# Hybrid transformer block: decayed recurrence, sink attention, gated feed-forward, final norm

A Trainium2 kernel in raw Bass, and a series of changes to it. Each change is traced through the code, then its result is given.

The kernel runs one block over 1024 tokens as a chain of `nc.Block()` sections, each giving the engines it uses their own instruction streams. The linear layers of `w_in`, `w_out`, `w_gate_up` and `w_down` go through `Layer`: weight columns are loaded into two slots, split into a high and a low part by the scalar and vector engines, and multiplied by the tensor engine in three products per chunk. `Jobs` assigns each result to one of eight PSUM banks; `claim` and `emptied` wait on `free`, `result` waits on `full`, and `done` and `read` attach the increments to the producing and consuming instructions. `Order` makes an engine wait for its own previous instruction to finish. Further named semaphores such as `s_shift`, `s_sgo`, `s_prod5` and `s_hl7` guard SBUF buffers that are reused from turn to turn.

## The inputs

The reference program's inputs, by name, type and shape:

~~~text
x: float32 [1, 1024, 1024]
norm_mix_g: float32 [1, 1024]
w_in: float32 [1, 1024, 2560]
mu_shift: float32 [1, 1792]
w0: float32 [1, 512]
w_up: float32 [1, 64, 512]
a0: float32 [1, 512]
a_up: float32 [1, 64, 512]
g_up: float32 [1, 128, 512]
k_k: float32 [1, 512]
k_a: float32 [1, 512]
r_k: float32 [1, 8, 64]
gn_g: float32 [1, 512]
gn_b: float32 [1, 512]
sinks: float32 [1, 8]
w_out: float32 [1, 1024, 1024]
norm_ffn_g: float32 [1, 1024]
w_gate_up: float32 [1, 1024, 5632]
w_down: float32 [1, 2816, 1024]
norm_final_g: float32 [1024]
~~~

## The kernel

This version passes the check below. Parts that the changes do not touch are left out, as marked.

~~~python
from contextlib import ExitStack
import numpy as np
import concourse.bass as bass
from concourse import mybir
ALU = mybir.AluOpType
ACT = mybir.ActivationFunctionType
AX_X = mybir.AxisListType.X
F32 = mybir.dt.float32
F32R = mybir.dt.float32r
U32 = mybir.dt.uint32
P = 128
T = 1024
D = 1024
NT = T // P
KD = D // P
HD = 64
H = 8
NP = H // 2
W = H * HD
NRW = 14
NAT = 6
NIN = NRW + NAT
FF = 2816
HALF = 512
GROUPS = [6, 6, 5, 5]
BAND = 192
DECAY = float(np.exp(-0.5))
EPS = 1e-6
GN_EPS = 64e-5
L2_EPS = 1e-12
NEG = -1e30
LEVELS = [1, 2, 4, 8, 16, 32, 64]
# ... lines 33 to 60 left out
def hybrid_block(nc, x, norm_mix_g, w_in, mu_shift, w0, w_up, a0, a_up, g_up, k_k, k_a, r_k, gn_g, gn_b,
                 sinks, w_out, norm_ffn_g, w_gate_up, w_down, norm_final_g, consts, bias_in, out):
    root = ExitStack()
    def sem(name):
        return root.enter_context(nc.semaphore(name))
    BASE = (nc.sbuf_base + 31) // 32 * 32
    K = 1024
# ... lines 68 to 73 left out
    sg_dram = nc.dram_tensor("sg_scratch", (T, W), F32, kind="Internal").ap()
    v_dram = nc.dram_tensor("v_scratch", (T, W), F32, kind="Internal").ap()
    with root:
        bank = [root.enter_context(nc.psum_tensor(f"bank{b}", [P, HALF], F32)) for b in range(8)]
        full = [sem(f"bank_full{b}") for b in range(8)]
        free = [sem(f"bank_free{b}") for b in range(8)]
        class Jobs:
# ... lines 81 to 93 left out
            def claim(self, pe, job, t):
                b = self.bank_of[job]
                pe.wait_ge(free[b], self.before(job, t))
                return bank[b]
            def done(self, mm, job):
                mm.then_inc(full[self.bank_of[job]], 1)
            def result(self, eng, job, t):
                b = self.bank_of[job]
                eng.wait_ge(full[b], self.before(job, t) + 1)
                return bank[b]
            def emptied(self, eng, job, t):
                eng.wait_ge(free[self.bank_of[job]], self.before(job, t) + 1)
            def read(self, ins, job):
                ins.then_inc(free[self.bank_of[job]], 1)
        class Order:
            def __init__(self, eng, name):
                self.eng, self.sem, self.n, self.turn, self.per = eng, sem(name), 0, 0, 0
            def __call__(self, ins):
                ins.then_inc(self.sem, 1)
                self.n += 1
                self.eng.wait_ge(self.sem, self.turn + self.n)
            def tile(self, t, per):
                assert self.per in (0, per) and (not self.per or self.n == self.origin + per)
# ... lines 117 to 136 left out
        J = Jobs([("par", 7), ("x00", 0), ("x01", 1), ("x10", 2), ("x11", 3)])
        with nc.Block() as block:
            @block.sync
            def _(sp):
                sp.dma_start(cst[:, :], consts).then_inc(s_cst, 16)
                rows = [(mu_shift, R_MU, NRW), (a0, R_A0, NP), (k_k, R_KK, NP), (k_a, R_KA, NP), (r_k, R_RK, NP),
                        (gn_g, R_GG, NP), (gn_b, R_GB, NP), (norm_mix_g, R_N1, KD), (norm_ffn_g, R_N2, KD)]
                for a, r, n in rows:
                    v = a[0] if len(a.shape) == 2 else a[0].rearrange("h n -> (h n)")
                    sp.dma_start(prow[r:r + n, :], v.rearrange("(j p) -> j p", p=P)).then_inc(s_par, 16)
                for t in range(NT):
                    if t >= 2:
                        sp.wait_ge(s_xs, t - 1)
                    sp.dma_start(xin[:, t % 2, :], x[0, t * P:(t + 1) * P, :]).then_inc(s_x[t % 2], 16)
# ... lines 151 to 165 left out
            def _(pe):
                pe.wait_ge(s_cst, 16)
                pe.wait_ge(s_par, 9 * 16)
                b = J.claim(pe, "par", 0)
                J.done(pe.transpose(b[:, 0:R_END], prow[0:R_END, :], ident[0:R_END, 0:R_END]), "par")
                for t in range(NT):
                    pe.wait_ge(s_xs, t + 1)
                    for g in range(2):
                        b = J.claim(pe, f"x{t % 2}{g}", t // 2)
                        for k in range(4):
                            mm = pe.transpose(b[:, k * P:(k + 1) * P], xs[:, t % 2, (4 * g + k) * P:(4 * g + k + 1) * P],
                                              ident)
                        J.done(mm, f"x{t % 2}{g}")
            @block.vector
            def _(dve):
                dve.memset(small[:, 32:33], EPS).then_inc(s_c0, 1)
                b = J.result(dve, "par", 0)
                J.read(dve.tensor_copy(par[:, :], b[:, 0:R_END]), "par")
                J.emptied(dve, "par", 0)
                for t in range(NT):
                    dve.wait_ge(s_sq, t + 1)
                    dve.reciprocal(small[:, 16 + t:17 + t], small[:, 8 + t:9 + t]).then_inc(s_rs, 1)
                    for g in range(2):
                        b = J.result(dve, f"x{t % 2}{g}", t // 2)
                        ch = slice(4 * g, 4 * g + 4)
                        c = slice(t * P, (t + 1) * P)
                        for k in range(4):
                            gain = par[:, R_N1 + 4 * g + k:R_N1 + 4 * g + k + 1]
                            ins = dve.tensor_scalar(hhi[:, 4 * g + k, c], b[:, k * P:(k + 1) * P], gain, None, ALU.mult)
                        ins.then_inc(s_hh, 1)
                        dve.wait_ge(s_hh, 2 * t + g + 1)
                        for k in range(4):
                            gain = par[:, R_N1 + 4 * g + k:R_N1 + 4 * g + k + 1]
                            ins = dve.scalar_tensor_tensor(hlo[:, 4 * g + k, c], b[:, k * P:(k + 1) * P], gain,
                                                           hhi[:, 4 * g + k, c].bitcast(F32), ALU.mult, ALU.subtract)
                        J.read(ins, f"x{t % 2}{g}")
        J.end(NT // 2)
        Jobs.base[7] -= NT // 2 - 1
        class Layer:
            def __init__(self, tag, view, kt, ring_kb, blocks):
                self.view, self.kt, self.blocks = view, kt, blocks
                self.raw = at(f"{tag}_raw", ring_kb, [P, 2, kt, P])
                self.hi = at(f"{tag}_whi", ring_kb + kt, [P, 2, kt, P], F32R)
                self.lo = at(f"{tag}_wlo", ring_kb + 2 * kt, [P, 2, kt, P], F32R)
                self.landed = [sem(f"{tag}_landed{s}") for s in range(2)]
                self.hi_ready = sem(f"{tag}_hi")
                self.lo_ready = sem(f"{tag}_lo")
                self.J = Jobs([(f"{s}{h}", 2 * s + h) for s in range(2) for h in range(2)])
            def load(self, sp, s, turn, column, rows=0, first=False):
                if not first:
                    sp.wait_ge(self.lo_ready, 2 * turn + (s - 1))
                sp.dma_start(self.raw[:, s, :, :], self.view[:, rows:rows + self.kt, bass.ds(column, P)]
                             ).then_inc(self.landed[s], 16)
            def split_hi(self, act, s, turn, first=False):
                act.wait_ge(self.landed[s], 16 * turn + 16)
                if not first:
                    self.J.result(act, f"{s}1", turn - 1)
                act.activation(self.hi[:, s, :, :], self.raw[:, s, :, :], ACT.Copy).then_inc(self.hi_ready, 1)
            def split_lo(self, dve, s, turn):
                dve.wait_ge(self.hi_ready, 2 * turn + (s + 1))
                dve.tensor_tensor(self.lo[:, s, :, :], self.raw[:, s, :, :], self.hi[:, s, :, :].bitcast(F32),
                                  ALU.subtract).then_inc(self.lo_ready, 1)
            def products(self, pe, s, turn, ahi, alo):
                pe.wait_ge(self.lo_ready, 2 * turn + (s + 1))
                for half in range(2):
                    o = self.J.claim(pe, f"{s}{half}", turn)
                    c = slice(half * HALF, half * HALF + HALF)
                    n, i = 3 * self.kt, 0
                    for k in range(self.kt):
                        for wpart, apart in ((self.hi, ahi), (self.hi, alo), (self.lo, ahi)):
                            mm = pe.matmul(o[:, :], wpart[:, s, k, :], apart[:, k, c], start=i == 0, stop=i == n - 1)
# ... lines 237 to 242 left out
        L = Layer("in", w_in_v, KD, 152, NIN)
        s_shift, s_z, s_praw = sem("s_shift"), sem("s_z"), sem("s_praw")
        nsh = NRW // 2
        with nc.Block() as block:
            @block.sync
            def _(sp):
                for s in range(2):
                    L.load(sp, s, 0, s * P, first=True)
                with sp.Fori(1, NIN // 2) as i:
                    for s in range(2):
                        L.load(sp, s, i, (2 * i + s) * P)
            @block.scalar
            def _(act):
                def to_praw(s, turn, first=False):
                    if not first:
                        act.wait_ge(s_shift, 2 * turn + s)
                    for half in range(2):
                        b = L.J.result(act, f"{s}{half}", turn)
                        ins = act.activation(praw[:, s, 4 + half * HALF:4 + (half + 1) * HALF], b[:, :], ACT.Copy)
                        L.J.read(ins, f"{s}{half}")
                def to_att(s, turn):
                    for half in range(2):
                        b = L.J.result(act, f"{s}{half}", turn)
                        ins = act.activation(att[:, bass.ds((turn - nsh) * 2 + s, 1), half * HALF:(half + 1) * HALF]
                                             .rearrange("p a n -> p (a n)"), b[:, :], ACT.Copy)
# ... lines 268 to 278 left out
                    for s in range(2):
                        to_att(s, i)
                        L.split_hi(act, s, i + 1)
                for s in range(2):
                    to_att(s, NIN // 2 - 1)
            @block.vector
            def _(dve):
                order = Order(dve, "shift_order")
                order(dve.memset(praw[:, :, 0:4], 0.0))
                dve.sem_inc(s_shift, 1)
                def shift(s, turn, dst, mu):
                    dve.wait_ge(s_shift, 2 * turn + (s + 1))
                    L.J.emptied(dve, f"{s}1", turn)
                    order(dve.tensor_tensor(pdif[:, :], praw[:, s, 3:3 + T], praw[:, s, 4:4 + T], ALU.subtract))
                    dve.scalar_tensor_tensor(dst, pdif[:, :], mu, praw[:, s, 4:4 + T], ALU.mult, ALU.add
                                             ).then_inc(s_shift, 1)
                for s in range(2):
                    L.split_lo(dve, s, 0)
                with dve.Fori(0, nsh - 1) as i:
                    order.tile(i, 2)
                    for s in range(2):
                        shift(s, i, rkv[:, bass.ds(2 * i + s, 1), :].rearrange("p a n -> p (a n)"),
                              par[:, bass.ds(2 * i + (s + R_MU), 1)])
                        L.split_lo(dve, s, i + 1)
                order.leave(nsh - 1)
                for s in range(2):
                    shift(s, nsh - 1, wg[:, s, :], par[:, R_MU + 12 + s:R_MU + 13 + s])
                    L.split_lo(dve, s, nsh)
                with dve.Fori(nsh, NIN // 2 - 1) as i:
# ... lines 308 to 310 left out
            def _(pe):
                with pe.Fori(0, NIN // 2) as i:
                    for s in range(2):
                        L.products(pe, s, i, hhi, hlo)
# ... lines 315 to 330 left out
        A = Jobs([("vt0", 0), ("vt1", 1), ("vt2", 2)])
        with nc.Block() as block:
            @block.sync
            def _(sp):
                sp.dma_start(bias[:, :, :], bias_in.rearrange("p (h n) -> p h n", h=H)).then_inc(s_bias, 16)
                sp.dma_start(snk[:, :], sinks.to_broadcast([P, H])).then_inc(s_snk, 16)
                sp.wait_ge(s_zero, 2)
                for e in range(2):
                    for g in range(2):
                        sp.dma_start(kpad[HD * e:HD * e + HD, e, g, HD:], att[HD * g:HD * g + HD, 4, :]).then_inc(s_kp, 16)
            @block.gpsimd
            def _(pool):
                pool.memset(vpad[:, :], 0.0).then_inc(s_zero, 1)
                pool.memset(kpad[:, :, :, :], 0.0).then_inc(s_zero, 1)
                pool.memset(pr[:, :, :], 0.0).then_inc(s_zero, 1)
            @block.scalar
            def _(act):
                act.wait_ge(s_zero, 1)
                act.activation(vpad[:, HD:HD + T], att[:, 5, :], ACT.Copy).then_inc(s_vp, 1)
                for n in range(3):
                    b = A.result(act, f"vt{n}", 0)
                    m = min(4, NT + 1 - 4 * n)
                    A.read(act.activation(vt[:, 4 * n:4 * n + m, :], b[:, 0:m * P], ACT.Copy), f"vt{n}")
            @block.tensor
            def _(pe):
                pe.wait_ge(s_vp, 1)
                for n in range(3):
                    b = A.claim(pe, f"vt{n}", 0)
                    m = min(4, NT + 1 - 4 * n)
                    for j in range(m):
                        mm = pe.transpose(b[:, j * P:(j + 1) * P], vpad[:, (4 * n + j) * P:(4 * n + j + 1) * P], ident)
                    A.done(mm, f"vt{n}")
        A.end(1)
        A = Jobs([(f"sc{p}", p) for p in range(NP)] + [(f"pt{p}", 4 + p) for p in range(NP)] + [("pv", 0)])
        with nc.Block() as block:
# ... lines 366 to 370 left out
            def _(pool):
                def body(t, later):
                    if later:
                        A.result(pool, "pv", t - 1)
                    pool.tensor_copy(qst[:, :, :], att[:, 0:NP, bass.ds(t * P, P)]).then_inc(s_st, 1)
                    pool.tensor_copy(vst[:, :, :], vt[:, bass.ds(t, 2), :]).then_inc(s_st, 1)
                tiles(pool, body)
# ... lines 378 to 408 left out
            def _(dve):
# ... lines 410 to 413 left out
                def body(t, later):
                    order.tile(t, 4)
# ... lines 416 to 426 left out
                    order(dve.tensor_tensor(st8[:, 1, :], st8[:, 0, :], snk[:, :], ALU.max))
                    dve.tensor_tensor(st8[:, 2, :], snk[:, :], st8[:, 1, :], ALU.subtract).then_inc(s_mx, 1)
                    dve.tensor_scalar(st8[:, 3, :], st8[:, 1, :], -1.0, None, ALU.mult).then_inc(s_mx, 1)
                    dve.wait_ge(s_pe, 9 * t + 9)
# ... lines 431 to 457 left out
        ab = at("ab", 72, [P, NP, T])
        lora = at("lora", 88, [P, 4, W])
        sq = at("sq", 96, [P, 2, T])
        tm = at("tm", 104, [P, 2, T])
        sgo = at("sgo", 112, [P, 2, W])
        vo = at("vo", 116, [P, 2, W])
        omka = small[:, 40:40 + NP]
        rT, kT, vT = rkv[:, 0:4, :], rkv[:, 4:8, :], rkv[:, 8:12, :]
        s_lz, s_lora, s_wd, s_gd = sem("s_lz"), sem("s_lora"), sem("s_wd"), sem("s_gd")
        s_sgo, s_sgd, s_vd = sem("s_sgo"), [sem("s_sgd0"), sem("s_sgd1")], [sem("s_vd0"), sem("s_vd1")]
        s_kkr, s_sqr, s_nrm, s_root, s_prod = sem("s_kkr"), sem("s_sqr"), sem("s_nrm"), sem("s_root"), sem("s_prod")
        B = Jobs([(f"{kind}{n}", n) for kind in ("a", "sg", "ss", "bs", "v", "g") for n in range(8)])
        with nc.Block() as block:
            @block.sync
            def _(sp):
                sp.dma_start(lora[:, 2, :], g_up[0]).then_inc(s_lora, 16)
                sp.dma_start(lora[:, 3, :], w0.to_broadcast([P, W])).then_inc(s_lora, 16)
                sp.wait_ge(s_lz, 1)
                sp.dma_start(lora[0:HD, 0, :], w_up[0]).then_inc(s_lora, 16)
                sp.dma_start(lora[HD:P, 1, :], a_up[0]).then_inc(s_lora, 16)
                for n in range(NT):
                    sp.wait_ge(s_sgo, n + 1)
                    sp.dma_start(sg_dram[n * P:(n + 1) * P, :], sgo[:, n % 2, :]).then_inc(s_sgd[n % 2], 16)
                for n in range(NT):
                    B.emptied(sp, f"v{n}", 0)
                    sp.dma_start(v_dram[n * P:(n + 1) * P, :], vo[:, n % 2, :]).then_inc(s_vd[n % 2], 16)
                for n in range(2):
                    sp.wait_ge(s_sgd[n], 16 * NT // 2)
                    sp.wait_ge(s_vd[n], 16 * NT // 2)
            @block.gpsimd
            def _(pool):
                pool.memset(lora[:, 0:2, :], 0.0).then_inc(s_lz, 1)
            @block.tensor
            def _(pe):
# ... lines 492 to 500 left out
                for kind, ready in (("ss", s_sqr), ("bs", s_prod)):
                    src = sq if kind == "ss" else tm
                    for n in range(8):
                        b = B.claim(pe, f"{kind}{n}", 0)
# ... lines 505 to 518 left out
            def _(act):
                act.activation(wg[0:HD, 0, :], wg[0:HD, 0, :], ACT.Tanh).then_inc(s_wd, 1)
                act.activation(wg[:, 1, :], wg[:, 1, :], ACT.Sigmoid).then_inc(s_gd, 1)
                for n in range(8):
                    b = B.result(act, f"a{n}", 0)
                    B.read(act.activation(ab[:, n // 2, (n % 2) * HALF:(n % 2 + 1) * HALF], b[:, :], ACT.Sigmoid,
                                          bias=par[:, R_A0 + n // 2:R_A0 + n // 2 + 1]), f"a{n}")
                for n in range(8):
                    B.emptied(act, f"sg{n}", 0)
                    act.activation(sgo[:, n % 2, :], sgo[:, n % 2, :], ACT.Sigmoid).then_inc(s_sgo, 1)
                for p in range(NP):
                    act.wait_ge(s_kkr, p + 1)
                    if p >= 2:
                        B.result(act, f"ss{2 * p - 3}", 0)
                    act.activation(sq[:, p % 2, :], kkn[:, p, :], ACT.Square).then_inc(s_sqr, 1)
                for p in range(NP):
                    act.wait_ge(s_nrm, 2 * p + 2)
                    act.activation(tm[:, p % 2, :], tm[:, p % 2, :], ACT.Sqrt).then_inc(s_root, 1)
                for n in range(8):
                    b = B.result(act, f"v{n}", 0)
                    if n >= 2:
                        act.wait_ge(s_vd[n % 2], 16 * (n // 2))
                    B.read(act.activation(vo[:, n % 2, :], b[:, :], ACT.Copy), f"v{n}")
            @block.vector
            def _(dve):
                order = Order(dve, "prep_order")
                order(dve.tensor_scalar(omka, par[:, R_KA:R_KA + NP], -1.0, 1.0, ALU.mult, ALU.add))
                for p in range(NP):
                    dve.tensor_scalar(kkn[:, p, :], kT[:, p, :], par[:, R_KK + p:R_KK + p + 1], None, ALU.mult
                                      ).then_inc(s_kkr, 1)
                for n in range(8):
                    b = B.result(dve, f"sg{n}", 0)
                    if n >= 2:
                        dve.wait_ge(s_sgd[n % 2], 16 * (n // 2))
                    ins = dve.tensor_tensor(sgo[:, n % 2, :], b[:, :], lora[:, 3, :], ALU.add)
                    B.read(ins, f"sg{n}")
                for p in range(NP):
                    for h in range(2):
                        n = 2 * p + h
                        b = B.result(dve, f"ss{n}", 0)
                        ins = dve.tensor_scalar(tm[:, p % 2, h * HALF:(h + 1) * HALF], b[:, :], L2_EPS * L2_EPS, None,
                                                ALU.max)
                        B.read(ins, f"ss{n}")
                        B.emptied(dve, f"ss{n}", 0)
                        dve.sem_inc(s_nrm, 1)
                    dve.wait_ge(s_root, p + 1)
                    order(dve.reciprocal(tm[:, p % 2, :], tm[:, p % 2, :]))
                    order(dve.tensor_tensor(kkn[:, p, :], kkn[:, p, :], tm[:, p % 2, :], ALU.mult))
                    order(dve.tensor_scalar(tm[:, p % 2, :], ab[:, p, :], par[:, R_KA + p:R_KA + p + 1],
                                            omka[:, p:p + 1], ALU.mult, ALU.add))
                    order(dve.tensor_tensor(kT[:, p, :], kT[:, p, :], tm[:, p % 2, :], ALU.mult))
                    order(dve.scalar_tensor_tensor(ab[:, p, :], kkn[:, p, :], -1.0, ab[:, p, :], ALU.mult, ALU.mult))
                for p in range(NP):
                    if p >= 2:
                        B.result(dve, f"bs{2 * p - 3}", 0)
                    dve.scalar_tensor_tensor(tm[:, p % 2, :], rT[:, p, :], par[:, R_RK + p:R_RK + p + 1], kT[:, p, :],
                                             ALU.mult, ALU.mult).then_inc(s_prod, 1)
                    for n in (2 * p, 2 * p + 1):
# ... lines 577 to 580 left out
                for n in range(8):
                    p, c = n // 2, slice((n % 2) * HALF, (n % 2 + 1) * HALF)
                    b = B.result(dve, f"g{n}", 0)
                    B.emptied(dve, f"bs{n}", 0)
                    dve.scalar_tensor_tensor(mix[:, p, c], mix[:, p, c], par[:, R_GB + p:R_GB + p + 1], b[:, :],
                                             ALU.add, ALU.mult)
                    B.read(dve.tensor_scalar(vT[:, p, c], b[:, :], par[:, R_GG + p:R_GG + p + 1], None, ALU.mult), f"g{n}")
        B.end(1)
        gT = vT
        apad = at("apad", 88, [P, H, 2, P])
        NB = at("NB", 96, [P, H, 2, P])
        KB = at("KB", 104, [P, H, 2, P])
        X = at("X", 112, [P, H, P])
        XT = at("XT", 116, [P, H, P])
# ... lines 595 to 602 left out
        em, ec, fac, mean, var, rstd, expo = (sm[:, i, :] for i in range(7))
        table = [("cum0", 0), ("cum1", 1)]
        table += [(f"ab{g}", 2 + g) for g in range(4)] + [("kb0", 6), ("kb1", 7), ("kb2", 0), ("kb3", 1)]
        table += [("bt", 2), ("kt", 3), ("x0", 4), ("x1", 5)]
        for n in range(1, 7):
            for g in range(2):
# ... lines 609 to 614 left out
        C = Jobs(table)
        s_z5, s_seen = sem("s_z5"), sem("s_seen")
        (s_sgt, s_vtk, s_e, s_ec, s_prod5, s_pad, s_nbm, s_x1t, s_S, s_oc, s_osq, s_var, s_rstd, s_on) = (
            sem(f"s5_{n}") for n in ("sg", "v", "exp", "ec", "prod", "pad", "mask", "x1t", "S", "oc", "osq", "var",
                                     "rstd", "on"))
        up = cst[:, C_UP:C_UP + 2 * P].bitcast(U32).unsqueeze(1).to_broadcast([P, 2, 2 * P])
        with nc.Block() as block:
            def tiles(eng, body):
                body(0, 0)
                with eng.Fori(1, NT) as t:
                    body(t, 1)
            @block.sync
            def _(sp):
                def body(t, later):
                    if later:
                        C.result(sp, "cum1", t - 1)
                    sp.dma_start(sgt[:, :], sg_dram[bass.ds(t * P, P), :]).then_inc(s_sgt, 16)
                    if later:
                        C.result(sp, "S", t - 1)
                    sp.dma_start(vtk[:, :], v_dram[bass.ds(t * P, P), :]).then_inc(s_vtk, 16)
                tiles(sp, body)
            @block.gpsimd
            def _(pool):
                pool.memset(apad[:, :, :, :], 0.0)
                pool.memset(NB[:, :, :, :], 0.0)
                pool.memset(KB[:, :, :, :], 0.0)
                pool.memset(Sn[:, :, :], 0.0)
                pool.memset(ec, 1.0)
                pool.memset(expo, -0.5).then_inc(s_z5, 1)
                def body(t, later):
                    pool.wait_ge(s_var, t + 1)
                    pool.sem_inc(s_seen, 1)
                    pool.tensor_scalar(rstd, var, 1.0 / HD, GN_EPS, ALU.mult, ALU.add).then_inc(s_rstd, 1)
                    pool.wait_ge(s_rstd, 2 * t + 1)
                    pool.tensor_tensor(rstd, rstd, expo, ALU.pow).then_inc(s_rstd, 1)
                pool.wait_ge(s_z5, 1)
                tiles(pool, body)
            @block.tensor
            def _(pe):
                pe.wait_ge(s_z5, 1)
                def body(t, later):
                    pe.wait_ge(s_sgt, 16 * t + 16)
                    for j in range(2):
                        b = C.claim(pe, f"cum{j}", t)
                        for p in (2 * j, 2 * j + 1):
                            mm = pe.matmul(b[:, (p % 2) * 2 * P:(p % 2 + 1) * 2 * P], sgt[:, p * P:(p + 1) * P],
                                           cst[:, C_CUM:C_CUM + 2 * P], start=p % 2 == 0, stop=p % 2 == 1,
                                           skip_group_check=True)
                        C.done(mm, f"cum{j}")
                    pe.wait_ge(s_pad, 4 * t + 4)
                    pe.wait_ge(s_prod5, 4 * t + 4)
                    for kind, m in (("ab", beta), ("kb", kappa)):
                        for g in range(4):
                            b = C.claim(pe, f"{kind}{g}", t)
                            for h in (2 * g, 2 * g + 1):
                                mm = pe.matmul(b[:, (h % 2) * 2 * P:(h % 2 + 1) * 2 * P], m[:, h // 2, :],
                                               apad[:, h, :, :].rearrange("p a n -> p (a n)"), start=h % 2 == 0,
                                               stop=h % 2 == 1, skip_group_check=True)
                            C.done(mm, f"{kind}{g}")
                    for kind, m in (("bt", beta), ("kt", kappa)):
                        b = C.claim(pe, kind, t)
                        for p in range(NP):
# ... lines 677 to 684 left out
                    for n in range(1, 7):
                        for g in range(2):
                            b = C.claim(pe, f"t{n}{g}", t)
                            C.emptied(pe, f"x{g}" if n == 1 else f"x{n - 1}{g}", t)
                            for j in range(4):
                                h = 4 * g + j
# ... lines 691 to 693 left out
                        for g in range(2):
                            C.emptied(pe, f"t{n}{g}", t)
                            if n > 1:
                                C.emptied(pe, f"y{n - 1}{g}", t)
# ... lines 698 to 713 left out
                    for p in range(NP):
                        pe.matmul(b[:, p * P:(p + 1) * P], alpha[:, p, :], S[:, p, :], start=p == 0, stop=False,
                                  skip_group_check=True)
                    for h in range(H):
                        mm = pe.matmul(b[:, h * HD:(h + 1) * HD], KB[:, h, 0, :], vtk[:, h * HD:(h + 1) * HD], start=False,
                                       stop=h == H - 1, skip_group_check=True)
                    C.done(mm, "R")
                    b = C.claim(pe, "U", t)
                    C.emptied(pe, "R", t)
                    for g in range(2):
                        C.emptied(pe, f"y6{g}", t)
                    for h in range(H):
                        mm = pe.matmul(b[:, h * HD:(h + 1) * HD], XT[:, h, :], rs_[:, h * HD:(h + 1) * HD], start=h == 0,
# ... lines 727 to 729 left out
                    for p in range(NP):
                        pe.matmul(b[:, p * P:(p + 1) * P], rho[:, p, :], S[:, p, :], start=p == 0, stop=False,
                                  skip_group_check=True)
                    for h in range(H):
                        pe.matmul(b[:, h * HD:(h + 1) * HD], KB[:, h, 1, :], vtk[:, h * HD:(h + 1) * HD], start=False,
                                  stop=False, skip_group_check=True)
                    C.emptied(pe, "U", t)
                    for h in range(H):
                        mm = pe.matmul(b[:, h * HD:(h + 1) * HD], NB[:, h, 1, :], us_[:, h * HD:(h + 1) * HD], start=False,
                                       stop=h == H - 1, skip_group_check=True)
                    C.done(mm, "O")
                    b = C.claim(pe, "S", t)
                    C.emptied(pe, "kt", t)
                    for p in range(NP):
                        c = slice(p * P, (p + 1) * P)
                        pe.matmul(b[:, c], kt_[:, c], vtk[:, c], start=p == 0, stop=False, skip_group_check=True)
                    for p in range(NP):
                        c = slice(p * P, (p + 1) * P)
                        mm = pe.matmul(b[:, c], bt[:, c], us_[:, c], start=False, stop=p == NP - 1, skip_group_check=True)
                    C.done(mm, "S")
                    b = C.claim(pe, "ot", t)
                    pe.wait_ge(s_on, t + 1)
# ... lines 752 to 757 left out
            def _(act):
                act.wait_ge(s_z5, 1)
                def body(t, later):
                    if later:
                        C.emptied(act, "ot", t - 1)
                    for j in range(2):
                        b = C.result(act, f"cum{j}", t)
# ... lines 765 to 770 left out
                        C.read(ins, f"cum{j}")
                    act.wait_ge(s_prod5, 4 * t + 2)
                    for i, m in enumerate((alpha, rho)):
                        for e in range(2):
# ... lines 775 to 792 left out
            def _(dve):
                order = Order(dve, "rec_order")
                dve.wait_ge(s_z5, 1)
                def body(t, later):
                    order.tile(t, 5)
                    c = bass.ds(t * P, P)
                    C.emptied(dve, "cum1", t)
                    dve.tensor_tensor(alpha[:, :, :], kkn[:, :, c], eex[:, :, :], ALU.mult).then_inc(s_prod5, 1)
                    dve.tensor_tensor(rho[:, :, :], rT[:, :, c], ein[:, :, :], ALU.mult).then_inc(s_prod5, 1)
                    dve.tensor_tensor(beta[:, :, :], ab[:, :, c], einv[:, :, :], ALU.mult).then_inc(s_prod5, 1)
                    dve.tensor_tensor(kappa[:, :, :], kT[:, :, c], einv[:, :, :], ALU.mult).then_inc(s_prod5, 1)
                    if later:
                        dve.wait_ge(s_ec, t)
# ... lines 806 to 874 left out
            def _(sp):
                for t in range(NT):
                    if t >= 2:
                        X6.result(sp, f"{t % 2}1", t // 2 - 1)
                    sp.dma_start(xtok[:, t % 2, :], x[0, t * P:(t + 1) * P, :]).then_inc(s_xt[t % 2], 16)
            @block.tensor
            def _(pe):
                for t in range(NT):
                    pe.wait_ge(s_xt[t % 2], 16 * (t // 2) + 16)
                    for g in range(2):
                        b = X6.claim(pe, f"{t % 2}{g}", t // 2)
                        for k in range(4):
                            mm = pe.transpose(b[:, k * P:(k + 1) * P],
                                              xtok[:, t % 2, (4 * g + k) * P:(4 * g + k + 1) * P], ident)
                        X6.done(mm, f"{t % 2}{g}")
            @block.scalar
            def _(act):
                for k in range(KD):
                    act.activation(mhi[:, k, :], mix[:, k, :], ACT.Copy).then_inc(s_m, 1)
            @block.vector
            def _(dve):
                for t in range(NT):
                    for g in range(2):
                        b = X6.result(dve, f"{t % 2}{g}", t // 2)
                        X6.read(dve.tensor_copy(x1[:, 4 * g:4 * g + 4, t * P:(t + 1) * P],
                                                b[:, :].rearrange("p (a n) -> p a n", a=4)), f"{t % 2}{g}")
                    dve.wait_ge(s_m, t + 1)
                    dve.tensor_tensor(mlo[:, t, :], mix[:, t, :], mhi[:, t, :].bitcast(F32), ALU.subtract)
        X6.end(NT // 2)
        L = Layer("out", w_out_v, KD, 104, KD)
        with nc.Block() as block:
            @block.sync
            def _(sp):
                for s in range(2):
                    L.load(sp, s, 0, s * P, first=True)
                with sp.Fori(1, KD // 2) as i:
                    for s in range(2):
                        L.load(sp, s, i, (2 * i + s) * P)
            @block.scalar
            def _(act):
                for s in range(2):
                    L.split_hi(act, s, 0, first=True)
                with act.Fori(1, KD // 2) as i:
                    for s in range(2):
                        L.split_hi(act, s, i)
# ... lines 920 to 935 left out
            def _(pe):
                with pe.Fori(0, KD // 2) as i:
                    for s in range(2):
                        L.products(pe, s, i, mhi, mlo)
# ... lines 940 to 947 left out
        with nc.Block() as block:
# ... lines 949 to 962 left out
            def _(pe):
                bs = [N2.claim(pe, f"{half}", 0) for half in range(2)]
                for k in range(KD):
                    pe.wait_ge(s_xsq, k + 1)
                    for half in range(2):
                        mm = pe.matmul(bs[half][:, :], ones, xsq[:, k % 2, half * HALF:(half + 1) * HALF], start=k == 0,
                                       stop=k == KD - 1, skip_group_check=True)
                        if k == KD - 1:
                            N2.done(mm, f"{half}")
                    if k < KD - 1:
                        mm.then_inc(s_kd, 1)
            @block.vector
            def _(dve):
                order = Order(dve, "n2_order")
                for half in range(2):
                    N2.emptied(dve, f"{half}", 0)
                order(dve.reciprocal(rsb[:, :], rsb[:, :]))
                for k in range(KD):
                    order(dve.scalar_tensor_tensor(ht[:, k % 2, :], x1[:, k, :], par[:, R_N2 + k:R_N2 + k + 1],
                                                   rsb[:, :], ALU.mult, ALU.mult))
                    dve.sem_inc(s_ht, 1)
                    dve.wait_ge(s_hh2, k + 1)
                    order(dve.tensor_tensor(h2lo[:, k, :], ht[:, k % 2, :], h2hi[:, k, :].bitcast(F32), ALU.subtract))
        N2.end(1)
        GM = max(GROUPS)
        hidhi, hidlo = at("hidhi", 152, [P, GM, T], F32R), at("hidlo", 152 + 4 * GM, [P, GM, T], F32R)
        sil, hid = at("sil", 128, [P, T]), at("hid", 132, [P, T])
        f0 = 0
        for gi, G in enumerate(GROUPS):
            L = Layer(f"gu{gi}", w_gu_v, KD, 104, 2 * G)
            s_sil, s_hid, s_hh7, s_hl7 = (sem(f"{n}{gi}") for n in ("s_sil", "s_hid", "s_hh7", "s_hl7"))
            with nc.Block() as block:
                @block.sync
                def _(sp):
                    for s in range(2):
                        L.load(sp, s, 0, s * FF + f0 * P, first=True)
                    with sp.Fori(1, G) as i:
                        for s in range(2):
                            L.load(sp, s, i, i * P + (s * FF + f0 * P))
                @block.scalar
                def _(act):
                    def hidden(turn, later):
                        if later:
                            act.wait_ge(s_hid, 2 * turn)
                        for half in range(2):
                            c = slice(half * HALF, (half + 1) * HALF)
                            b = L.J.result(act, f"0{half}", turn)
                            L.J.read(act.activation(sil[:, c], b[:, :], ACT.Silu), f"0{half}")
                        act.wait_ge(s_hid, 2 * turn + 2)
                        act.activation(hidhi[:, bass.ds(turn, 1), :].rearrange("p a n -> p (a n)"), hid[:, :], ACT.Copy
                                       ).then_inc(s_hh7, 1)
                    for s in range(2):
                        L.split_hi(act, s, 0, first=True)
                    for s in range(2):
                        L.split_hi(act, s, 1)
                    hidden(0, 0)
                    with act.Fori(1, G - 1) as i:
                        for s in range(2):
                            L.split_hi(act, s, i + 1)
                        hidden(i, 1)
                    hidden(G - 1, 1)
                @block.vector
                def _(dve):
                    def hidden(turn):
                        dve.wait_ge(s_hl7, turn + 1)
                        for half in range(2):
                            c = slice(half * HALF, (half + 1) * HALF)
                            L.J.emptied(dve, f"0{half}", turn)
                            b = L.J.result(dve, f"1{half}", turn)
                            L.J.read(dve.tensor_tensor(hid[:, c], b[:, :], sil[:, c], ALU.mult), f"1{half}")
                            L.J.emptied(dve, f"1{half}", turn)
                            dve.sem_inc(s_hid, 1)
                        dve.wait_ge(s_hh7, turn + 1)
                        dve.tensor_tensor(hidlo[:, bass.ds(turn, 1), :].rearrange("p a n -> p (a n)"), hid[:, :],
                                          hidhi[:, bass.ds(turn, 1), :].rearrange("p a n -> p (a n)").bitcast(F32),
                                          ALU.subtract).then_inc(s_hl7, 1)
                    dve.sem_inc(s_hl7, 1)
                    for s in range(2):
                        L.split_lo(dve, s, 0)
                    with dve.Fori(0, G - 1) as i:
                        for s in range(2):
                            L.split_lo(dve, s, i + 1)
                        hidden(i)
                    hidden(G - 1)
                @block.tensor
                def _(pe):
                    with pe.Fori(0, G) as i:
                        for s in range(2):
                            L.products(pe, s, i, h2hi, h2lo)
            L.J.end(G)
            L = Layer(f"dn{gi}", w_dn_v, G, 104, KD)
            with nc.Block() as block:
                @block.sync
                def _(sp):
                    for s in range(2):
                        L.load(sp, s, 0, s * P, rows=f0, first=True)
                    with sp.Fori(1, KD // 2) as i:
                        for s in range(2):
                            L.load(sp, s, i, (2 * i + s) * P, rows=f0)
                @block.scalar
                def _(act):
                    for s in range(2):
                        L.split_hi(act, s, 0, first=True)
                    with act.Fori(1, KD // 2) as i:
                        for s in range(2):
                            L.split_hi(act, s, i)
# ... lines 1069 to 1084 left out
                def _(pe):
                    with pe.Fori(0, KD // 2) as i:
                        for s in range(2):
                            L.products(pe, s, i, hidhi, hidlo)
# ... lines 1089 to 1095 left out
        F = Jobs([(f"{t}{g}", 2 * t + g) for t in range(2) for g in range(2)])
        with nc.Block() as block:
            @block.sync
            def _(sp):
                sp.dma_start(gfin[:, :], norm_final_g.unsqueeze(0).to_broadcast([P, D])).then_inc(s_gf, 16)
                for t in range(NT):
                    sp.wait_ge(s_f3, t + 1)
                    sp.dma_start(out[0, t * P:(t + 1) * P, :], fin[:, t % 2, :]).then_inc(s_out[t % 2], 16)
                for n in range(2):
                    sp.wait_ge(s_out[n], 16 * NT // 2)
            @block.tensor
            def _(pe):
                for t in range(NT):
                    for g in range(2):
                        b = F.claim(pe, f"{t % 2}{g}", t // 2)
                        for k in range(4):
                            mm = pe.transpose(b[:, k * P:(k + 1) * P], x1[:, 4 * g + k, t * P:(t + 1) * P], ident)
                        F.done(mm, f"{t % 2}{g}")
# ... lines 1114 to 1130 left out
            def _(dve):
                dve.wait_ge(s_gf, 16)
                for t in range(NT):
                    dve.wait_ge(s_f1, 2 * t + 2)
                    dve.reciprocal(st[:, 2, t:t + 1], st[:, 1, t:t + 1]).then_inc(s_f2, 1)
                    dve.wait_ge(s_f2, t + 1)
                    dve.scalar_tensor_tensor(fin[:, t % 2, :], xo[:, t % 2, :], st[:, 2, t:t + 1], gfin[:, :],
                                             ALU.mult, ALU.mult).then_inc(s_f3, 1)
        F.end(NT // 2)
_INS = ["x", "norm_mix_g", "w_in", "mu_shift", "w0", "w_up", "a0", "a_up", "g_up", "k_k", "k_a", "r_k", "gn_g", "gn_b",
        "sinks", "w_out", "norm_ffn_g", "w_gate_up", "w_down", "norm_final_g"]
def kernel(**inputs):
# ... lines 1143 to 1148 left out
    for name, a in given.items():
        arrays[f"in_{name}"] = a
        args.append(nc.dram_tensor(f"in_{name}", a.shape, mybir.dt.from_np(a.dtype), kind="ExternalInput").ap())
    args.append(nc.dram_tensor("out_0", (1, T, D), F32, kind="ExternalOutput").ap())
# ... lines 1153 to 1156 left out
~~~

## The check

Each version is built for the chip and then run in the instruction-level simulator with its race detector on. The run must end, and the outputs must be finite and agree with the reference within bounds. A version can fail by a data race (a PSUM bank conflict among them), a semaphore race, a deadlock, NaN or inf, wrong values, a read of memory that it has not written, or a refusal by the build. The simulator fills memory that was never written with NaN and refuses most reads of bytes that still belong to an earlier tile.

## Change 1, to the kernel above

This one passes the check and is taken as given; a later change starts from it.

~~~diff
--- before.py
+++ after.py
@@ -285,9 +285,8 @@
             def _(dve):
                 order = Order(dve, "shift_order")
                 order(dve.memset(praw[:, :, 0:4], 0.0))
-                dve.sem_inc(s_shift, 1)
                 def shift(s, turn, dst, mu):
-                    dve.wait_ge(s_shift, 2 * turn + (s + 1))
+                    dve.wait_ge(s_shift, 2 * turn + s)
                     L.J.emptied(dve, f"{s}1", turn)
                     order(dve.tensor_tensor(pdif[:, :], praw[:, s, 3:3 + T], praw[:, s, 4:4 + T], ALU.subtract))
                     dve.scalar_tensor_tensor(dst, pdif[:, :], mu, praw[:, s, 4:4 + T], ALU.mult, ALU.add
~~~

## Change 2, on top of change 1

This one passes the check and is taken as given; some later changes start from it.

~~~diff
--- before.py
+++ after.py
@@ -255,7 +255,7 @@
             def _(act):
                 def to_praw(s, turn, first=False):
                     if not first:
-                        act.wait_ge(s_shift, 2 * turn + s)
+                        act.wait_ge(s_shift, 2 * turn + (s - 1))
                     for half in range(2):
                         b = L.J.result(act, f"{s}{half}", turn)
                         ins = act.activation(praw[:, s, 4 + half * HALF:4 + (half + 1) * HALF], b[:, :], ACT.Copy)
@@ -463,7 +463,7 @@
         omka = small[:, 40:40 + NP]
         rT, kT, vT = rkv[:, 0:4, :], rkv[:, 4:8, :], rkv[:, 8:12, :]
         s_lz, s_lora, s_wd, s_gd = sem("s_lz"), sem("s_lora"), sem("s_wd"), sem("s_gd")
-        s_sgo, s_sgd, s_vd = sem("s_sgo"), [sem("s_sgd0"), sem("s_sgd1")], [sem("s_vd0"), sem("s_vd1")]
+        s_pre, s_sgo, s_sgd, s_vd = sem("s_pre"), sem("s_sgo"), [sem("s_sgd0"), sem("s_sgd1")], [sem("s_vd0"), sem("s_vd1")]
         s_kkr, s_sqr, s_nrm, s_root, s_prod = sem("s_kkr"), sem("s_sqr"), sem("s_nrm"), sem("s_root"), sem("s_prod")
         B = Jobs([(f"{kind}{n}", n) for kind in ("a", "sg", "ss", "bs", "v", "g") for n in range(8)])
         with nc.Block() as block:
@@ -738,7 +738,6 @@
                                        stop=h == H - 1, skip_group_check=True)
                     C.done(mm, "O")
                     b = C.claim(pe, "S", t)
-                    C.emptied(pe, "kt", t)
                     for p in range(NP):
                         c = slice(p * P, (p + 1) * P)
                         pe.matmul(b[:, c], kt_[:, c], vtk[:, c], start=p == 0, stop=False, skip_group_check=True)
~~~

## Change 3, on top of change 2

~~~diff
--- before.py
+++ after.py
@@ -626,7 +626,7 @@
             def _(sp):
                 def body(t, later):
                     if later:
-                        C.result(sp, "cum1", t - 1)
+                        C.emptied(sp, "cum1", t - 1) if False else C.result(sp, "cum1", t - 1)
                     sp.dma_start(sgt[:, :], sg_dram[bass.ds(t * P, P), :]).then_inc(s_sgt, 16)
                     if later:
                         C.result(sp, "S", t - 1)
@@ -738,6 +738,7 @@
                                        stop=h == H - 1, skip_group_check=True)
                     C.done(mm, "O")
                     b = C.claim(pe, "S", t)
+                    C.emptied(pe, "kt", t)
                     for p in range(NP):
                         c = slice(p * P, (p + 1) * P)
                         pe.matmul(b[:, c], kt_[:, c], vtk[:, c], start=p == 0, stop=False, skip_group_check=True)
@@ -1022,7 +1023,7 @@
                 @block.vector
                 def _(dve):
                     def hidden(turn):
-                        dve.wait_ge(s_hl7, turn + 1)
+                        dve.wait_ge(s_hl7, turn)
                         for half in range(2):
                             c = slice(half * HALF, (half + 1) * HALF)
                             L.J.emptied(dve, f"0{half}", turn)
@@ -1034,7 +1035,6 @@
                         dve.tensor_tensor(hidlo[:, bass.ds(turn, 1), :].rearrange("p a n -> p (a n)"), hid[:, :],
                                           hidhi[:, bass.ds(turn, 1), :].rearrange("p a n -> p (a n)").bitcast(F32),
                                           ALU.subtract).then_inc(s_hl7, 1)
-                    dve.sem_inc(s_hl7, 1)
                     for s in range(2):
                         L.split_lo(dve, s, 0)
                     with dve.Fori(0, G - 1) as i:
~~~

The change starts `s_hl7` at zero with its wait lowered to match, restores the `kt` wait before the `S` products, and wraps one `sgt` wait in a constant conditional. Two things are to be checked: whether `hid` is rewritten only after the previous turn's subtraction into `hidlo` has read it, and whether `sgt` is reloaded only after the `cum1` products have read it.

Each turn of `hidden` writes `hid` with two multiplies and ends in the subtraction that reads `hid` and raises `s_hl7` by one. The semaphore starts at zero, so after the subtractions of turns 0 to turn - 1 it stands at exactly `turn`. `dve.wait_ge(s_hl7, turn)` asks for that number: turn 1 needs turn 0's subtraction, and turn 5 of a group of 6 needs all five before it. The scalar engine's copy into `hidhi` has read `hid` too, because each subtraction stands behind `dve.wait_ge(s_hh7, turn + 1)`. The rewrite of `hid` follows both readers.

The condition written into the `sgt` wait is the constant `False`, so Python calls only `C.result(sp, "cum1", t - 1)`. That waits on `full[1]`, which `C.done(mm, f"cum{j}")` raises on the matmul with p = 3. Matmuls complete in program order, so p = 0, 1 and 2 have read `sgt` as well, and the load is issued after them.

The restored `C.emptied(pe, "kt", t)` waits for a bank that the same tile filled earlier, as the kernel above does.

Verdict: it passes the check.

Result: the version passed the check.

## Change 4, on top of change 2

~~~diff
--- before.py
+++ after.py
@@ -524,6 +524,7 @@
                                           bias=par[:, R_A0 + n // 2:R_A0 + n // 2 + 1]), f"a{n}")
                 for n in range(8):
                     B.emptied(act, f"sg{n}", 0)
+                    act.wait_ge(s_pre, n + 1)
                     act.activation(sgo[:, n % 2, :], sgo[:, n % 2, :], ACT.Sigmoid).then_inc(s_sgo, 1)
                 for p in range(NP):
                     act.wait_ge(s_kkr, p + 1)
@@ -551,6 +552,7 @@
                         dve.wait_ge(s_sgd[n % 2], 16 * (n // 2))
                     ins = dve.tensor_tensor(sgo[:, n % 2, :], b[:, :], lora[:, 3, :], ALU.add)
                     B.read(ins, f"sg{n}")
+                    dve.engine_nop().then_inc(s_pre, 1) if False else dve.sem_inc(s_pre, 1)
                 for p in range(NP):
                     for h in range(2):
                         n = 2 * p + h
@@ -626,7 +628,7 @@
             def _(sp):
                 def body(t, later):
                     if later:
-                        C.result(sp, "cum1", t - 1)
+                        C.emptied(sp, "cum1", t - 1) if False else C.result(sp, "cum1", t - 1)
                     sp.dma_start(sgt[:, :], sg_dram[bass.ds(t * P, P), :]).then_inc(s_sgt, 16)
                     if later:
                         C.result(sp, "S", t - 1)
@@ -738,6 +740,7 @@
                                        stop=h == H - 1, skip_group_check=True)
                     C.done(mm, "O")
                     b = C.claim(pe, "S", t)
+                    C.emptied(pe, "kt", t)
                     for p in range(NP):
                         c = slice(p * P, (p + 1) * P)
                         pe.matmul(b[:, c], kt_[:, c], vtk[:, c], start=p == 0, stop=False, skip_group_check=True)
@@ -988,7 +991,7 @@
         f0 = 0
         for gi, G in enumerate(GROUPS):
             L = Layer(f"gu{gi}", w_gu_v, KD, 104, 2 * G)
-            s_sil, s_hid, s_hh7, s_hl7 = (sem(f"{n}{gi}") for n in ("s_sil", "s_hid", "s_hh7", "s_hl7"))
+            s_sil, s_hid, s_hh7 = sem(f"s_sil{gi}"), sem(f"s_hid{gi}"), sem(f"s_hh7{gi}")
             with nc.Block() as block:
                 @block.sync
                 def _(sp):
@@ -1022,7 +1025,6 @@
                 @block.vector
                 def _(dve):
                     def hidden(turn):
-                        dve.wait_ge(s_hl7, turn + 1)
                         for half in range(2):
                             c = slice(half * HALF, (half + 1) * HALF)
                             L.J.emptied(dve, f"0{half}", turn)
@@ -1033,8 +1035,7 @@
                         dve.wait_ge(s_hh7, turn + 1)
                         dve.tensor_tensor(hidlo[:, bass.ds(turn, 1), :].rearrange("p a n -> p (a n)"), hid[:, :],
                                           hidhi[:, bass.ds(turn, 1), :].rearrange("p a n -> p (a n)").bitcast(F32),
-                                          ALU.subtract).then_inc(s_hl7, 1)
-                    dve.sem_inc(s_hl7, 1)
+                                          ALU.subtract)
                     for s in range(2):
                         L.split_lo(dve, s, 0)
                     with dve.Fori(0, G - 1) as i:
~~~

The change adds an `s_pre` handshake around `sgo`, restores the `kt` wait, wraps one `sgt` wait in a constant conditional, and removes `s_hl7` with its wait and increments. Two things are to be checked: whether `s_pre` reaches every count the scalar engine waits for, and whether `hid` is rewritten only after the previous turn's subtraction into `hidlo` has finished reading it.

The line with `if False` evaluates to `dve.sem_inc(s_pre, 1)`, once per n, eight times, and the scalar engine waits for n + 1, at most 8. Addition n >= 2 waits on `s_sgd[n % 2]` for store n - 2, which follows Sigmoid n - 2, which needs `s_pre` at n - 1, raised straight after addition n - 2. The chain runs backwards only, so every count is reached.

Turn 0's subtraction into `hidlo` reads `hid` and now carries no increment. Turn 1's first multiply overwrites half of `hid`. The waits between are `hi_ready` in two `split_lo` calls, `emptied` of "00" and `result` of "10". The products behind that result use weights split by `split_lo(dve, 1, 1)`, issued before turn 0's `hidden`. `s_hh7` was waited for before the subtraction. The newest vector instruction known finished is turn 0's second multiply, so the write of `hid` races with the subtraction's read.

The Trainium skill's page "PSUM — Partial Sum Buffer" calls the VectorE queue strict FIFO, so a chip would start two splits in between; that orders their starts, while the detector asks for the read's completion.

Verdict: it fails with a data race.

Result: the version failed with a data race.

~~~text
RaceCondition: Single-core race (core 0)
WRITE(hid_3668) without proper synchronization with prior op READ(hid_3668) which is DVE instruction #921, but this WRITE is only synchronized with DVE instructions through #920.
Prior Instruction I-3809 : DVE TensorTensor out=[dt.float32r@hidlo_3666_set:R[DVE_tmp_3816][[6144, 128], [1, 1024]]] in=[dt.float32@hid_3668_set:[[1024, 128], [1, 1024]], dt.float32@hidhi_3665_set:R[DVE_tmp_3814][[6144, 128], [1, 1024]]] op=AluOpType.subtract 
Current Instruction I-3796 : DVE TensorTensor wait:S[bank_full2]>=R[DVE_tmp_3793] out=[dt.float32@hid_3668_set:[[1024, 128], [1, 512]]] in=[dt.float32@bank2_set:[[512, 128], [1, 512]], dt.float32@sil_3667_set:[[1024, 128], [1, 512]]] op=AluOpType.mult  update:S[bank_free2]++1
~~~

## Change 5, to the kernel above

~~~diff
--- before.py
+++ after.py
@@ -1024,7 +1024,7 @@
                 @block.vector
                 def _(dve):
                     def hidden(turn):
-                        dve.wait_ge(s_hl7, turn + 1)
+                        dve.wait_ge(s_hl7, turn)
                         for half in range(2):
                             c = slice(half * HALF, (half + 1) * HALF)
                             L.J.emptied(dve, f"0{half}", turn)
~~~

The change lowers the `s_hl7` wait at the top of the vector engine's `hidden` by one and keeps the opening increment of that semaphore. Two things are to be checked: whether `hid` is rewritten only after the previous turn's subtraction into `hidlo` has finished reading it, and whether the scalar engine's copy into `hidhi` has read `hid` before that rewrite.

`dve.sem_inc(s_hl7, 1)` runs once before the loop, and each turn's subtraction adds one more, so after m subtractions `s_hl7` is m + 1. The lowered wait asks for `turn`, which is met by m = turn - 1. At turn 1 it asks for 1, and the opening increment alone supplies that. Turn 0's subtraction, which reads the whole of `hid`, need not have finished when turn 1's first multiply writes `hid[:, c]` for half 0.

No other wait closes the gap. `emptied` of "00" follows the scalar engine's Silu, `result` of "10" follows products whose weights were split before turn 0's `hidden`, and `hi_ready` follows scalar splits. All vector work these prove finished precedes the subtraction.

The scalar engine's copy raises `s_hh7` when it completes, and the vector engine waits for `turn + 1` on it before each subtraction, so that reader of `hid` is done before the rewrite. The subtraction's read is not, and the race on `hid` remains. A strict FIFO vector queue starts two splits between the two instructions on a chip; the detector asks for a semaphore all the same.

Verdict: it fails with a data race.

Result: the version failed with a data race.

~~~text
RaceCondition: Single-core race (core 0)
WRITE(hid_3653) without proper synchronization with prior op READ(hid_3653) which is DVE instruction #921, but this WRITE is only synchronized with DVE instructions through #920.
Prior Instruction I-3796 : DVE TensorTensor out=[dt.float32r@hidlo_3651_set:R[DVE_tmp_3803][[6144, 128], [1, 1024]]] in=[dt.float32@hid_3653_set:[[1024, 128], [1, 1024]], dt.float32@hidhi_3650_set:R[DVE_tmp_3801][[6144, 128], [1, 1024]]] op=AluOpType.subtract  update:S[s_hl70]++1
Current Instruction I-3783 : DVE TensorTensor wait:S[bank_full2]>=R[DVE_tmp_3780] out=[dt.float32@hid_3653_set:[[1024, 128], [1, 512]]] in=[dt.float32@bank2_set:[[512, 128], [1, 512]], dt.float32@sil_3652_set:[[1024, 128], [1, 512]]] op=AluOpType.mult  update:S[bank_free2]++1
~~~

## Change 6, on top of change 2

~~~diff
--- before.py
+++ after.py
@@ -180,8 +180,8 @@
             def _(dve):
                 dve.memset(small[:, 32:33], EPS).then_inc(s_c0, 1)
                 b = J.result(dve, "par", 0)
-                J.read(dve.tensor_copy(par[:, :], b[:, 0:R_END]), "par")
-                J.emptied(dve, "par", 0)
+                dve.tensor_copy(par[:, :], b[:, 0:R_END]).then_inc(s_pc, 1)
+                dve.wait_ge(s_pc, 1)
                 for t in range(NT):
                     dve.wait_ge(s_sq, t + 1)
                     dve.reciprocal(small[:, 16 + t:17 + t], small[:, 8 + t:9 + t]).then_inc(s_rs, 1)
@@ -286,7 +286,6 @@
                 order = Order(dve, "shift_order")
                 order(dve.memset(praw[:, :, 0:4], 0.0))
                 def shift(s, turn, dst, mu):
-                    dve.wait_ge(s_shift, 2 * turn + s)
                     L.J.emptied(dve, f"{s}1", turn)
                     order(dve.tensor_tensor(pdif[:, :], praw[:, s, 3:3 + T], praw[:, s, 4:4 + T], ALU.subtract))
                     dve.scalar_tensor_tensor(dst, pdif[:, :], mu, praw[:, s, 4:4 + T], ALU.mult, ALU.add
@@ -524,6 +523,7 @@
                                           bias=par[:, R_A0 + n // 2:R_A0 + n // 2 + 1]), f"a{n}")
                 for n in range(8):
                     B.emptied(act, f"sg{n}", 0)
+                    act.wait_ge(s_pre, n + 1)
                     act.activation(sgo[:, n % 2, :], sgo[:, n % 2, :], ACT.Sigmoid).then_inc(s_sgo, 1)
                 for p in range(NP):
                     act.wait_ge(s_kkr, p + 1)
@@ -551,6 +551,7 @@
                         dve.wait_ge(s_sgd[n % 2], 16 * (n // 2))
                     ins = dve.tensor_tensor(sgo[:, n % 2, :], b[:, :], lora[:, 3, :], ALU.add)
                     B.read(ins, f"sg{n}")
+                    dve.engine_nop().then_inc(s_pre, 1) if False else dve.sem_inc(s_pre, 1)
                 for p in range(NP):
                     for h in range(2):
                         n = 2 * p + h
@@ -626,7 +627,7 @@
             def _(sp):
                 def body(t, later):
                     if later:
-                        C.result(sp, "cum1", t - 1)
+                        C.emptied(sp, "cum1", t - 1) if False else C.result(sp, "cum1", t - 1)
                     sp.dma_start(sgt[:, :], sg_dram[bass.ds(t * P, P), :]).then_inc(s_sgt, 16)
                     if later:
                         C.result(sp, "S", t - 1)
@@ -738,6 +739,7 @@
                                        stop=h == H - 1, skip_group_check=True)
                     C.done(mm, "O")
                     b = C.claim(pe, "S", t)
+                    C.emptied(pe, "kt", t)
                     for p in range(NP):
                         c = slice(p * P, (p + 1) * P)
                         pe.matmul(b[:, c], kt_[:, c], vtk[:, c], start=p == 0, stop=False, skip_group_check=True)
@@ -1022,7 +1024,7 @@
                 @block.vector
                 def _(dve):
                     def hidden(turn):
-                        dve.wait_ge(s_hl7, turn + 1)
+                        dve.wait_ge(s_hl7, turn)
                         for half in range(2):
                             c = slice(half * HALF, (half + 1) * HALF)
                             L.J.emptied(dve, f"0{half}", turn)
@@ -1034,7 +1036,6 @@
                         dve.tensor_tensor(hidlo[:, bass.ds(turn, 1), :].rearrange("p a n -> p (a n)"), hid[:, :],
                                           hidhi[:, bass.ds(turn, 1), :].rearrange("p a n -> p (a n)").bitcast(F32),
                                           ALU.subtract).then_inc(s_hl7, 1)
-                    dve.sem_inc(s_hl7, 1)
                     for s in range(2):
                         L.split_lo(dve, s, 0)
                     with dve.Fori(0, G - 1) as i:
~~~

The change signals the `par` copy through `s_pc` instead of `J.read`, removes the `s_shift` wait in `shift`, adds an `s_pre` handshake, restores the `kt` wait and renumbers `s_hl7`. Two things are to be checked: whether `free[7]` reaches the counts that later claims of bank 7 wait for, and whether `pdif` is rewritten only after the previous shift has read it.

`read` is the method that raises `free`, and `par` is the only job that `J` places on bank 7. `Jobs.base[7] -= NT // 2 - 1` takes 3 back so that one use stays counted, but with `s_pc` in its place the copy no longer adds to `free[7]`. The next claim of bank 7 is `pt3`, from `(f"pt{p}", 4 + p)`, and it waits for a count that `free[7]` misses by one. That is a fault, in the attention block.

The shift block comes earlier. Shift 0 writes `pdif` inside `order(...)`, and its `scalar_tensor_tensor` then reads `pdif` and raises `s_shift`, which the vector engine no longer waits for. Before shift 1 stand a `split_lo`, which waits on `hi_ready`, and `L.J.emptied(dve, "11", 0)`. The latter follows `to_praw(1, 0)`, whose own wait is at most 2 * 0 + (1 - 1) = 0. Neither needs shift 0's read finished; only its `pdif` write is known complete. Shift 1's subtraction overwrites `pdif` with no wait on that read, a data race met before `pt3` is claimed.

Verdict: it fails with a data race.

Result: the version failed with a data race.

~~~text
RaceCondition: Single-core race (core 0)
WRITE(pdif_436) without proper synchronization with prior op READ(pdif_436) which is DVE instruction #143, but this WRITE is only synchronized with DVE instructions through #142.
Prior Instruction I-620 : DVE TensorScalarPtr out=[dt.float32@rkv_52_set:R[DVE_tmp_618][[12288, 128], [1, 1024]]] in=[dt.float32@pdif_436_set:[[1024, 128], [1, 1024]], dt.float32@par_50_set:R[DVE_tmp_623][[54, 128], [1, 1]], dt.float32@praw_435_set+4:[[2056, 128], [1, 1024]]] op0=AluOpType.mult reverse0=False op1=AluOpType.add reverse1=False apply_transpose=False is_tensor_scalar_addr=False is_scalar_tensor_tensor=True is_tensor_tensor_scan=False negate_second_output=False  update:S[s_shift]++1
[cut]
~~~

## Change 7, on top of change 2

~~~diff
--- before.py
+++ after.py
@@ -524,6 +524,7 @@
                                           bias=par[:, R_A0 + n // 2:R_A0 + n // 2 + 1]), f"a{n}")
                 for n in range(8):
                     B.emptied(act, f"sg{n}", 0)
+                    act.wait_ge(s_pre, n + 1)
                     act.activation(sgo[:, n % 2, :], sgo[:, n % 2, :], ACT.Sigmoid).then_inc(s_sgo, 1)
                 for p in range(NP):
                     act.wait_ge(s_kkr, p + 1)
@@ -551,6 +552,7 @@
                         dve.wait_ge(s_sgd[n % 2], 16 * (n // 2))
                     ins = dve.tensor_tensor(sgo[:, n % 2, :], b[:, :], lora[:, 3, :], ALU.add)
                     B.read(ins, f"sg{n}")
+                    dve.engine_nop().then_inc(s_pre, 1) if False else dve.sem_inc(s_pre, 1)
                 for p in range(NP):
                     for h in range(2):
                         n = 2 * p + h
@@ -626,7 +628,7 @@
             def _(sp):
                 def body(t, later):
                     if later:
-                        C.result(sp, "cum1", t - 1)
+                        C.emptied(sp, "cum1", t - 1) if False else C.result(sp, "cum1", t - 1)
                     sp.dma_start(sgt[:, :], sg_dram[bass.ds(t * P, P), :]).then_inc(s_sgt, 16)
                     if later:
                         C.result(sp, "S", t - 1)
@@ -738,6 +740,7 @@
                                        stop=h == H - 1, skip_group_check=True)
                     C.done(mm, "O")
                     b = C.claim(pe, "S", t)
+                    C.emptied(pe, "kt", t)
                     for p in range(NP):
                         c = slice(p * P, (p + 1) * P)
                         pe.matmul(b[:, c], kt_[:, c], vtk[:, c], start=p == 0, stop=False, skip_group_check=True)
@@ -1022,7 +1025,7 @@
                 @block.vector
                 def _(dve):
                     def hidden(turn):
-                        dve.wait_ge(s_hl7, turn + 1)
+                        dve.wait_ge(s_hl7, turn)
                         for half in range(2):
                             c = slice(half * HALF, (half + 1) * HALF)
                             L.J.emptied(dve, f"0{half}", turn)
@@ -1034,7 +1037,6 @@
                         dve.tensor_tensor(hidlo[:, bass.ds(turn, 1), :].rearrange("p a n -> p (a n)"), hid[:, :],
                                           hidhi[:, bass.ds(turn, 1), :].rearrange("p a n -> p (a n)").bitcast(F32),
                                           ALU.subtract).then_inc(s_hl7, 1)
-                    dve.sem_inc(s_hl7, 1)
                     for s in range(2):
                         L.split_lo(dve, s, 0)
                     with dve.Fori(0, G - 1) as i:
~~~

The change adds an `s_pre` handshake before each Sigmoid on `sgo`, restores the `kt` wait, wraps one `sgt` wait in a constant conditional, and starts `s_hl7` at zero with its wait lowered. Two things are to be checked: whether each Sigmoid starts only after the addition into `sgo` has landed, and whether `hid` is rewritten only after the previous subtraction into `hidlo` has read it.

The addition that writes `sgo[:, n % 2, :]` is passed to `B.read(ins, f"sg{n}")`, so it raises `free[n]` itself. The Trainium skill's page "PSUM — Partial Sum Buffer" says an update attached to an engine instruction fires on its completion. `B.emptied(act, f"sg{n}", 0)` therefore holds each Sigmoid until the addition has landed. The extra wait for `n + 1` on `s_pre` is fed by one `dve.sem_inc(s_pre, 1)` per n, eight against a highest wait of 8. Addition n >= 2 needs store n - 2, hence Sigmoid n - 2, hence `s_pre` at n - 1, raised just after addition n - 2, so no circle forms.

In `hidden`, the subtraction reads `hid` and raises `s_hl7`, which starts at zero. Before the multiplies of a turn, `dve.wait_ge(s_hl7, turn)` asks for the subtractions of turns 0 to turn - 1, all of them: 1 at turn 1, 5 at turn 5. The scalar copy into `hidhi` has finished before each subtraction through `s_hh7`. `hid` is rewritten behind both of its readers.

Verdict: it passes the check.

Result: the version passed the check.

## Change 8, on top of change 2

~~~diff
--- before.py
+++ after.py
@@ -524,6 +524,7 @@
                                           bias=par[:, R_A0 + n // 2:R_A0 + n // 2 + 1]), f"a{n}")
                 for n in range(8):
                     B.emptied(act, f"sg{n}", 0)
+                    act.wait_ge(s_pre, n + 1)
                     act.activation(sgo[:, n % 2, :], sgo[:, n % 2, :], ACT.Sigmoid).then_inc(s_sgo, 1)
                 for p in range(NP):
                     act.wait_ge(s_kkr, p + 1)
@@ -551,6 +552,7 @@
                         dve.wait_ge(s_sgd[n % 2], 16 * (n // 2))
                     ins = dve.tensor_tensor(sgo[:, n % 2, :], b[:, :], lora[:, 3, :], ALU.add)
                     B.read(ins, f"sg{n}")
+                    dve.engine_nop().then_inc(s_pre, 1) if False else dve.sem_inc(s_pre, 1)
                 for p in range(NP):
                     for h in range(2):
                         n = 2 * p + h
@@ -626,7 +628,7 @@
             def _(sp):
                 def body(t, later):
                     if later:
-                        C.result(sp, "cum1", t - 1)
+                        C.emptied(sp, "cum1", t - 1) if False else C.result(sp, "cum1", t - 1)
                     sp.dma_start(sgt[:, :], sg_dram[bass.ds(t * P, P), :]).then_inc(s_sgt, 16)
                     if later:
                         C.result(sp, "S", t - 1)
@@ -661,7 +663,6 @@
                                            skip_group_check=True)
                         C.done(mm, f"cum{j}")
                     pe.wait_ge(s_pad, 4 * t + 4)
-                    pe.wait_ge(s_prod5, 4 * t + 4)
                     for kind, m in (("ab", beta), ("kb", kappa)):
                         for g in range(4):
                             b = C.claim(pe, f"{kind}{g}", t)
@@ -1022,7 +1023,7 @@
                 @block.vector
                 def _(dve):
                     def hidden(turn):
-                        dve.wait_ge(s_hl7, turn + 1)
+                        dve.wait_ge(s_hl7, turn)
                         for half in range(2):
                             c = slice(half * HALF, (half + 1) * HALF)
                             L.J.emptied(dve, f"0{half}", turn)
@@ -1034,7 +1035,6 @@
                         dve.tensor_tensor(hidlo[:, bass.ds(turn, 1), :].rearrange("p a n -> p (a n)"), hid[:, :],
                                           hidhi[:, bass.ds(turn, 1), :].rearrange("p a n -> p (a n)").bitcast(F32),
                                           ALU.subtract).then_inc(s_hl7, 1)
-                    dve.sem_inc(s_hl7, 1)
                     for s in range(2):
                         L.split_lo(dve, s, 0)
                     with dve.Fori(0, G - 1) as i:
~~~

The change adds an `s_pre` handshake around `sgo`, wraps one `sgt` wait in a constant conditional, renumbers `s_hl7` from zero, and removes the tensor engine's `s_prod5` wait before the `ab` and `kb` products. Two things are to be checked: whether `hid` is rewritten only after the previous subtraction into `hidlo` has read it, and whether `beta` and `kappa` are completely written before those products read them.

`s_hl7` starts at zero and gains one with each subtraction that reads `hid`. `dve.wait_ge(s_hl7, turn)` stands ahead of the multiplies, so turn 1 needs one subtraction finished and turn 5 needs five. The rewrite of `hid` follows the previous turn's read.

For the recurrence the vector engine forms `alpha`, `rho`, `beta` and `kappa` in that order, each raising `s_prod5` by one. The scalar engine waits for `4 * t + 2`, which covers `alpha` and `rho`, and its two-by-two loop over `(alpha, rho)` matches the four counts in `pe.wait_ge(s_pad, 4 * t + 4)`. In tile 0 the tensor engine then claims bank 2 for `ab0`, whose `free` count concerns earlier blocks, and multiplies by `beta[:, 0, :]`.

What it has waited for reaches back to `rho`, the second product. `beta` is the third, and no wait on the way asks for `s_prod5` above 2, so the matmul can read `beta` while it is being written: a data race. `kappa`, the fourth, lacks the same count, but the `kb` products come after eight `ab` matmuls, so `beta` is met first.

Verdict: it fails with a data race.

Result: the version failed with a data race.

~~~text
RaceCondition: Single-core race (core 0)
READ(beta_1715) without proper synchronization with prior op WRITE(beta_1715) which is DVE instruction #356, but this READ is only synchronized with DVE instructions through #355.
Prior Instruction I-2655 : DVE TensorTensor out=[dt.float32@beta_1715_set:[[512, 128], [1, 512]]] in=[dt.float32@ab_1244_set:[[4096, 128], [1024, 4], [1, 128]], dt.float32@einv_1718_set:[[512, 128], [1, 512]]] op=AluOpType.mult  update:S[s5_prod]++1
Current Instruction I-1808 :  PE Matmult wait:S[bank_free2]>=29 out=[dt.float32@bank2_set:[[512, 128], [1, 256]]] in=[dt.float32@apad_1707_set:[[2048, 128], [1, 256]], dt.float32@beta_1715_set:[[512, 128], [1, 128]]] start_tensor_calc=True stop_tensor_calc=False tile_size=(128, 128) tile_position=(0, 0) 
~~~
